# A change to a kernel

A Trainium2 kernel in raw Bass. Each change is traced through the code before it is run; then its result is given, and at the end why.

## The inputs

From the reference program:

~~~python
D_MODEL = 1024
BATCH = 1
SEQ = 512
DEPTH = 1
DEC_BATCH = 8
DEC_SEQ = 1
PAST_LEN = 1024
PAGE_SIZE = 128
MIX_WIDTH = D_MODEL
MLA_WIDTH = D_MODEL // 2
POOL_WIDTH = MIX_WIDTH - MLA_WIDTH
MLA_HEADS = 4
V_HEAD = MLA_WIDTH // MLA_HEADS
QK_NOPE = 128
QK_ROPE = 64
Q_LORA = 384
KV_LORA = 256
MLA_SCALE = (QK_NOPE + QK_ROPE) ** -0.5
Q_BLOCK = 128
POOL_WINDOWS = (2, 4, 8, 16)
POOL_GROUPS = len(POOL_WINDOWS)
POOL_GROUP_W = POOL_WIDTH // POOL_GROUPS
POOL_STATE = max(POOL_WINDOWS) - 1
N_MEM = 256
MEM_HEADS = 4
MEM_HEAD_DIM = D_MODEL // MEM_HEADS
MEM_SCALE = MEM_HEAD_DIM ** -0.5
D_FF = -(-8 * D_MODEL // (3 * 256)) * 256
IN_WIDTH = Q_LORA + KV_LORA + QK_ROPE + POOL_WIDTH
ROPE_THETA = 10000.0
EPS = 1e-6
kernel_name = "hymba_mla_pool_memxattn_step"
~~~

The reference program's inputs, by name, type and shape:

~~~text
x_prompt: float32 [1, 512, 1024]
x_sample: float32 [8, 1, 1024]
mem_prompt: float32 [1, 256, 1024]
cache_kv_latent: float32 [1, 80, 128, 256]
cache_k_rope: float32 [1, 80, 128, 64]
cache_pool: float32 [1, 8, 15, 512]
cache_mem_k: float32 [1, 8, 256, 4, 256]
cache_mem_v: float32 [1, 8, 256, 4, 256]
page_table: int32 [8, 8]
norm_mix: float32 [1, 1024]
w_in: float32 [1, 1024, 1216]
q_norm: float32 [1, 384]
w_uq: float32 [1, 384, 768]
kv_norm: float32 [1, 256]
w_uk: float32 [1, 256, 4, 128]
w_uv: float32 [1, 256, 4, 128]
w_pool: float32 [1, 4, 128, 128]
pool_scale: float32 [1, 512]
w_out: float32 [1, 1024, 1024]
norm_x: float32 [1, 1024]
mem_norm: float32 [1, 1024]
w_xq: float32 [1, 1024, 1024]
w_mk: float32 [1, 1024, 1024]
w_mv: float32 [1, 1024, 1024]
w_xo: float32 [1, 1024, 1024]
norm_ffn: float32 [1, 1024]
w_gate: float32 [1, 1024, 2816]
w_up: float32 [1, 1024, 2816]
w_down: float32 [1, 2816, 1024]
norm_final: float32 [1024]
~~~

## The kernel

This version passes the check below. Parts that the changes do not touch are left out, as marked.

~~~python
from contextlib import ExitStack
import numpy as np
import concourse.bass as bass
from concourse import mybir
F32 = mybir.dt.float32
F32R = mybir.dt.float32r
I32 = mybir.dt.int32
ALU = mybir.AluOpType
ACT = mybir.ActivationFunctionType
AX = mybir.AxisListType.X
P = 128
D = 1024
KD = D // P
TP = 512
NB = 8
T = TP + NB
TH = T // 2
HALF = [(0, TH), (TH, T)]
PROMPT = [(0, TH), (TH, TP)]
NH = 4
QL, KVL, RP, PW = 384, 256, 64, 512
NOPE = 128
QH = NOPE + RP
KQ = QL // P
PAGE, NPG = 128, 8
NPHYS = 80
TPP = PAGE * NPG // P
NMEM = 256
MD = 256
FF = 2816
NF = FF // P
WINDOWS = (2, 4, 8, 16)
NST = 15
EPS = 1e-6
MLA_SCALE = float(QH) ** -0.5
MEM_SCALE = float(MD) ** -0.5
BIG = -3.0e38
G_MIX, G_X, G_FFN, G_FIN, G_MEM, G_PS, G_Q, G_KV = 0, 8, 16, 24, 32, 40, 44, 47
NG = 49
NC_CONST = 3 * P + 2 * T + 4 * 16
RAW, SPL = 2, 3
RING = 6
S_IN = 0
S_UQ = S_IN + 10
S_POOL = S_UQ + 3
S_UV = S_POOL + 1
S_OUT = S_UV + 1
S_MK = S_OUT + KD
S_MV = S_MK + KD
S_XQ = S_MV + KD
S_XO = S_XQ + KD
S_FFN = S_XO + KD
S_DOWN = S_FFN + 2 * NF
DPART = [(0, 8), (8, 16), (16, 22)]
NSLOT = S_DOWN + 3 * KD
class Order:
    def __init__(self, keys):
        self.at = {k: n for n, k in enumerate(keys)}
        assert len(self.at) == len(keys)
    def __getitem__(self, key):
        return self.at[key]
def units():
    return [(h, i) for h in range(NH) for i in range(4)]
# ... lines 64 to 219 left out
ROOTS = ["n1", "nq", "nkv", "mem", "nx", "nf", "nz"]
def in_value(m, f):
    if m < 3:
        return ("cq", m, f)
    if m < 5:
        return ("ckv", m - 3, f)
    return ("krx", f) if m == 5 else ("up", m - 6, f)
BY_LOW = ("wuk", "py", "ql", "pt", "uv", "pv", "uvs", "mt", "cpt", "cpv")
BY_VALUE = {
# ... lines 229 to 234 left out
def build(nc, a, consts, outs):
    (y_p, y_s, o_kvp, o_krp, o_poolp, o_mk, o_mv, o_kvs, o_krs, o_pools) = outs
    BANK, VAL, SPLIT = Order(bank_order()), Order(val_order()), Order(split_order())
    ctx = ExitStack()
    with ctx:
        base = -(-nc.sbuf_base // 64) * 64
        RB = T * 4
        where = {"at": base}
        def take(n):
            at = where["at"]
            where["at"] = at + -(-n // 32) * 32
            assert where["at"] <= nc.sbuf_usable_end, where["at"]
            return at
        def at(name, shape, dt, offset):
            return nc.alloc_sbuf_tensor_at(name, [P] + shape, dt, offset=offset)
        def keep(name, shape, dt=F32):
            return at(name, shape, dt, take(4 * int(np.prod(shape))))
        xT = keep("xT", [KD, T])
# ... lines 253 to 255 left out
        ident = keep("ident", [P])
        perm = keep("perm", [P])
        mask = keep("mask", [P])
        rcnt = keep("rcnt", [4, 16])
        ones = keep("ones", [P])
        gT = keep("gT", [64])
        rstd = keep("rstd", [T])
# ... lines 263 to 270 left out
        cols = keep("cols", [8, NB, NH])
        diag = keep("diag", [NB * NH])
        osv = keep("osv", [2, NH, NB])
        ps_ = keep("ps_", [4, NB])
        page_ids = keep("page_ids", [NB * NPG], I32)
        b0 = take(16 * RB)
        B_hi = at("B_hi", [KD, T], F32R, b0)
        B_lo = at("B_lo", [KD, T], F32R, b0 + KD * RB)
# ... lines 279 to 281 left out
        g0 = where["at"]
# ... lines 283 to 285 left out
        rope_s = keep("rope_s", [T])
        cT = keep("cT", [2, T])
        kr = keep("kr", [T])
        cT_hi = keep("cT_hi", [2, TP], F32R)
        cT_lo = keep("cT_lo", [2, TP], F32R)
        kr_hi = keep("kr_hi", [TP], F32R)
        kr_lo = keep("kr_lo", [TP], F32R)
        cn_hi = keep("cn_hi", [4, KVL], F32R)
        cn_lo = keep("cn_lo", [4, KVL], F32R)
        wuk_hi = keep("wuk_hi", [NH, KVL], F32R)
        wuk_lo = keep("wuk_lo", [NH, KVL], F32R)
        cp_T = at("cp_T", [4, NB * NST], F32, a0 + 4 * RB)
        o_cq = take(6 * RB)
        cqg_hi = at("cqg_hi", [3, T], F32R, o_cq)
        cqg_lo = at("cqg_lo", [3, T], F32R, o_cq + 3 * RB)
        PT_hi = at("PT_hi", [4, TP], F32R, o_cq)
        prob = at("prob", [2, TP], F32, o_cq + 4 * TP * 4)
        o_ring = take(20480)
        c_ring = at("c_ring", [2, TPP, KVL], F32, o_ring)
        r_ring = at("r_ring", [2, TPP, RP], F32, o_ring + 16384)
        x_nat = at("x_nat", [5, D], F32, o_ring)
        up = at("up", [4, NST + T], F32, o_ring)
        ws1 = at("ws1", [NST + T], F32, o_ring + 8576)
        ws2 = at("ws2", [NST + T], F32, o_ring + 10720)
        pm = at("pm", [T], F32, o_ring + 12864)
# ... lines 311 to 317 left out
        o_b1, o_b2, o_b3 = b0, b0 + 4 * RB, b0 + 12 * RB
# ... lines 319 to 330 left out
        smp_nat = at("smp_nat", [KVL + RP], F32, o_b3 + 5120)
        us_nat = at("us_nat", [PW], F32, g0)
        ut_nat = at("ut_nat", [PW], F32, g0 + RB)
        cTs = at("cTs", [2, 2, TPP, P], F32, b0)
        rTs = at("rTs", [2, TPP // 2, P], F32, b0 + 16384)
        Dm = at("Dm", [NB, TPP, NH], F32, b0 + 20480)
        Pm = at("Pm", [NB, TPP, NH], F32, b0 + 21504)
# ... lines 338 to 374 left out
        ps = ctx.enter_context(nc.psum_tensor("ps", [P, 8, 512], F32))
        accS, accO = ps[:, 6], ps[:, 7]
        def sem(name):
            return ctx.enter_context(nc.semaphore(name))
# ... lines 379 to 384 left out
        hi, lo = sem("hi"), sem("lo")
# ... lines 386 to 388 left out
        consts_in, gains_in, x_in, wuk_in, cp_in, rope_in, ids_in, mem_in = (
            sem(n) for n in ("consts_in", "gains_in", "x_in", "wuk_in", "cp_in", "rope_in", "ids_in", "mem_in"))
        ones_set, pads_set = sem("ones_set"), sem("pads_set")
        winsum = sem("winsum")
        c_in = [sem(f"c_in{i}") for i in range(2)]
        c_used = [sem(f"c_used{i}") for i in range(2)]
        kv_in = [sem(f"kv_in{i}") for i in range(K3)]
        v_used = sem("v_used")
        mem_sq = sem("mem_sq")
# ... lines 398 to 400 left out
        stored = sem("stored")
        kv_st = sem("kv_st")
        y_st = [sem(f"y_st{i}") for i in range(2)]
        def gain(row):
            return gT[:, row:row + 1]
        def full(eng, key):
            n = BANK[key]
            eng.wait_ge(bank_full[n % RING], n // RING + 1)
            return ps[:, n % RING]
        own_frees = [0] * RING
        free_count = {}
        for n, key in enumerate(bank_order()):
            if key[0] not in BY_LOW and key[0] not in BY_VALUE:
                own_frees[n % RING] += 1
                free_count[key] = own_frees[n % RING]
        def freed(eng, key):
            if key[0] in BY_LOW:
                eng.wait_ge(lo, SPLIT[key] + 1)
            elif key[0] in BY_VALUE:
                eng.wait_ge(val, VAL[BY_VALUE[key[0]](*key[1:])] + 1)
            else:
                eng.wait_ge(bank_free[BANK[key] % RING], free_count[key])
        def frees(ins, key):
            assert key in free_count
            ins.then_inc(bank_free[BANK[key] % RING], 1)
        w_in, w_uq, w_uv = a["w_in"][0], a["w_uq"][0], a["w_uv"][0]
        def columns(w, c0, k0=0, k1=KD, n=P):
            return w[k0 * P:k1 * P, c0:c0 + n].rearrange("(k p) n -> p k n", p=P)
        slots = []
        def slot(k, n, parts):
            slots.append((k, n, parts))
# ... lines 432 to 480 left out
        def pieces(s):
            n = slots[s][0] * slots[s][1]
            return [(0, n // 2), (n // 2, n)]
        def w(s, k, c0=0, n=P):
            o = k * slots[s][1] + c0
            return whi[:, s % SPL, o:o + n], wlo[:, s % SPL, o:o + n]
        block = ctx.enter_context(nc.Block())
        @block.sync
        def _(sp):
            def load_w(s):
                if s >= RAW:
                    sp.wait_ge(w_lo, 2 * (s - RAW + 1))
                k, n, parts = slots[s]
                view = wraw[:, s % RAW, 0:k * n].rearrange("p (k n) -> p k n", k=k)
                for c0, width, src in parts:
                    sp.dma_start(view[:, :, c0:c0 + width], src).then_inc(w_loaded[s % RAW], 16)
            c = 0
            for t, n in ((ident, P), (perm, P), (mask, P)):
                sp.dma_start(t[:, :], consts[:, c:c + n]).then_inc(consts_in, 16)
                c += n
            row = 0
            for name, n in (("norm_mix", 8), ("norm_x", 8), ("norm_ffn", 8), ("norm_final", 8), ("mem_norm", 8),
                            ("pool_scale", 4), ("q_norm", 3), ("kv_norm", 2)):
                g = a[name] if name == "norm_final" else a[name][0]
                sp.dma_start(gains[row:row + n, :], g.rearrange("(c p) -> c p", p=P)).then_inc(gains_in, 16)
                row += n
            sp.dma_start(x_nat[0:NB, 4, :], a["x_sample"].rearrange("b t d -> (b t) d")).then_inc(x_in, 16)
# ... lines 508 to 512 left out
            sp.dma_start(cp_nat[0:NB * NST, :], a["cache_pool"][0].rearrange("b t c -> (b t) c")).then_inc(cp_in, 16)
            sp.dma_start(rope_c[:, :], consts[:, c:c + T]).then_inc(rope_in, 16)
            sp.dma_start(rope_s[:, :], consts[:, c + T:c + 2 * T]).then_inc(rope_in, 16)
            sp.dma_start(rcnt[:, :, :], consts[:, c + 2 * T:].rearrange("p (g n) -> p g n", g=4)).then_inc(rope_in, 16)
            sp.dma_start(page_ids[0:1, :], a["page_table"].rearrange("(o b) i -> o (b i)", o=1)).then_inc(ids_in, 16)
            sp.dma_start(o_pools[0, :, 0:NST - 1, :], a["cache_pool"][0, :, 1:NST, :]).then_inc(stored, 16)
            for s in range(2, S_OUT + 3):
                load_w(s)
            kv_pages = a["cache_kv_latent"][0].rearrange("n (p j) r -> n p j r", j=TPP)
            kr_pages = a["cache_k_rope"][0].rearrange("n (p j) r -> n p j r", j=TPP)
            sp.wait_ge(ids_in, 16)
            sp.wait_ge(lo, SPLIT["pm", 3] + 1)
            full(sp, ("ut",))
            for keys in (True, False):
                with sp.Fori(0, NB // 2) as it:
                    for u in range(2):
                        sp.wait_ge(c_used[u], it + (0 if keys else NB // 2))
                        for i in range(NPG):
                            page = sp.value_load(page_ids[0:1, bass.ds(it * 2 * NPG + (u * NPG + i), 1)],
                                                 min_val=0, max_val=NPHYS - 1)
                            rows = slice(16 * i, 16 * i + 16)
                            sp.dma_start(c_ring[rows, u, :, :],
                                         kv_pages[bass.ds(page, 1)].rearrange("o p j r -> (o p) j r")).then_inc(c_in[u], 16)
                            if keys:
                                sp.dma_start(r_ring[rows, u, :, :],
                                             kr_pages[bass.ds(page, 1)].rearrange("o p j r -> (o p) j r")).then_inc(c_in[u], 16)
            sp.wait_ge(lo, SPLIT["uvs",] + 1)
            for t in range(2):
                sp.dma_start(m_nat[:, t, :], a["mem_prompt"][0, t * P:(t + 1) * P, :]).then_inc(mem_in, 16)
# ... lines 542 to 544 left out
            for n in range(2 * NB):
# ... lines 546 to 549 left out
                src = a["cache_mem_k" if n < NB else "cache_mem_v"][0, n % NB]
                sp.dma_start(kv_ring[:, n % K3, :, :], src.rearrange("(p m) h d -> p m (h d)", m=2)).then_inc(kv_in[n % K3], 16)
            for s in range(S_XO + 2, NSLOT):
                load_w(s)
            sp.wait_ge(stored, 16 * 7)
            sp.wait_ge(kv_st, 32)
            sp.wait_ge(y_st[0], 48)
            sp.wait_ge(y_st[1], 32)
        @block.gpsimd
        def _(gp):
            steps, done = [0], [0]
            def step(ins):
                steps[0] += 1
                ins.then_inc(gp_step, 1)
                gp.wait_ge(gp_step, steps[0])
            gp.memset(ones[:, :], 1.0).then_inc(ones_set, 1)
            gp.wait_ge(ones_set, 1)
            def squares(norm, src, chunks, at_):
                prev = {"n1": None, "nq": "n1", "nkv": "nq", "nx": "nkv", "nf": "nx", "nz": "nf"}[norm]
                for c in range(chunks):
                    for f in (0, 1):
                        if norm == "n1":
                            gp.wait_ge(val, VAL["x1", c] + 1 if f == 0 else VAL["xs1",] + 1)
                        else:
                            gp.wait_ge(val, VAL[src, c, f] + 1)
                        if c == 0 and prev:
                            full(gp, ("ssq", prev, f))
                        c0, c1 = HALF[f]
                        x = at_(c)[:, c0:c1]
                        if c == 0:
                            step(gp.tensor_tensor(acc[:, c0:c1], x, x, ALU.mult))
                        else:
                            step(gp.tensor_tensor(sq[:, :], x, x, ALU.mult))
                            ins = gp.tensor_tensor(acc[:, c0:c1], acc[:, c0:c1], sq[:, :], ALU.add)
                            if c == chunks - 1:
                                ins.then_inc(sums, 1)
                                done[0] += 1
                                gp.wait_ge(sums, done[0])
                            else:
                                step(ins)
            squares("n1", "x1", KD, lambda c: xT[:, c, :])
            full(gp, ("in", 0, 0))
            gp.memset(up[:, :, 0:NST], 0.0).then_inc(pads_set, 1)
            gp.wait_ge(pads_set, 1)
            squares("nq", "cq", 3, lambda c: cq[:, c, :])
            squares("nkv", "ckv", 2, lambda c: cT[:, c, :])
            full(gp, ("in", 9, 1))
            for i, t in enumerate((qr_hi, qr_lo)):
                for h in range(NH):
                    r0 = RP * (1 - h % 2)
                    gp.memset(t[r0:r0 + RP, h, :].bitcast(F32), 0.0).then_inc(pads_set, 1)
                    gp.wait_ge(pads_set, NH * i + h + 2)
            for g in range(4):
                gp.wait_ge(val, VAL["up", g, 1] + 1)
                if g:
                    gp.wait_ge(val, VAL["pm", g - 1] + 1)
                src = up[:, g, :]
                n = NST + T
                for lvl in range(g + 1):
# ... lines 609 to 611 left out
                    if lvl == g:
                        ins.then_inc(winsum, 1)
                        gp.wait_ge(winsum, g + 1)
                    else:
                        step(ins)
                    src = dst
            squares("nx", "xo1", KD, lambda c: xT[:, c, :])
            squares("nf", "xo2", KD, lambda c: xT[:, c, :])
            squares("nz", "xo3", KD, lambda c: xT[:, c, :])
        @block.scalar
        def _(act):
            splits = [0]
            def split_w(s):
                if s >= NSLOT:
                    return
                act.wait_ge(w_loaded[s % RAW], landed[s])
                if s >= SPL:
                    used(act, s - SPL)
                for c0, c1 in pieces(s):
                    act.activation(whi[:, s % SPL, c0:c1], wraw[:, s % RAW, c0:c1], ACT.Copy).then_inc(w_hi, 1)
            def high(key, dst, src, scale=1.0):
                assert SPLIT[key] == splits[0], key
                splits[0] += 1
                act.activation(dst, src, ACT.Copy, scale=scale).then_inc(hi, 1)
            def after(key):
                act.wait_ge(val, VAL[key] + 1)
            def stage(key, dst, src):
                frees(act.activation(dst, src, ACT.Copy), key)
            def roots(norm, t):
                after(("ms", norm) if norm == "mem" else ("ms", norm, 1))
                act.activation(t, t, ACT.Sqrt).then_inc(root, 1)
# ... lines 643 to 701 left out
            for t in range(4):
                freed(act, ("ct", t))
                high(("cn", t), cn_hi[:, t, :], c_nat[:, t, :])
            act.dma_start(o_kvp[0, 0].rearrange("(t p) r -> p t r", p=P), c_nat[:, :, :]).then_inc(stored, 16)
            freed(act, ("kt",))
            act.dma_start(o_krp[0, 0].rearrange("(t p) r -> p t r", p=P), kr_nat[:, :, :]).then_inc(stored, 16)
            freed(act, ("smp",))
            act.dma_start(o_kvs[0].rearrange("b t r -> (b t) r"), smp_nat[0:NB, 0:KVL]).then_inc(stored, 16)
            act.dma_start(o_krs[0].rearrange("b t r -> (b t) r"), smp_nat[0:NB, KVL:KVL + RP]).then_inc(stored, 16)
            freed(act, ("us",))
            act.dma_start(o_pools[0, :, NST - 1, :], us_nat[0:NB, :]).then_inc(stored, 16)
            freed(act, ("ut",))
            act.dma_start(o_poolp[0, 0], ut_nat[0:NST, :]).then_inc(stored, 16)
            for r in (0, 1):
                high(("ql", 0, r), ql_hi[:, r, :], full(act, ("ql", 0, r)))
            split_w(S_UV + 2)
            us = units()
            def exps(n):
                h, i = us[n]
                b = full(act, ("s", h, i))
                after(("negm", h, i))
                frees(act.activation(prob[:, n % 2, 0:(i + 1) * P], b[:, 0:(i + 1) * P], ACT.Exp,
                                     bias=stat[:, 1, n % 2:n % 2 + 1], scale=MLA_SCALE,
                                     accum_out=stat[:, 2, n % 2:n % 2 + 1]), ("s", h, i))
# ... lines 726 to 746 left out
            after(("dif",))
            act.activation(Pm[:, :, :, :], Dm[:, :, :, :], ACT.Exp, scale=MLA_SCALE).then_inc(s_exp, 1)
            act.activation(cols[:, 5], cols[:, 4], ACT.Exp, scale=MLA_SCALE).then_inc(s_exp, 1)
            after(("osum",))
            high(("osum",), ols_hi[:, :, :, :], osv[:, :, :, :])
# ... lines 752 to 798 left out
            def cexps(h):
                after(("cnegm", h))
                for ip in (0, 1):
                    b = full(act, ("cs", h, ip))
                    for i in (0, 1):
                        c = 2 * ip + i
                        ins = act.activation(Pc[:, h % 2, ip, i, :], b[:, i * NMEM:(i + 1) * NMEM], ACT.Exp,
                                             bias=cstat[:, 1, h % 2, c:c + 1], scale=MEM_SCALE,
                                             accum_out=cstat[:, 2, h % 2, c:c + 1])
                    frees(ins, ("cs", h, ip))
# ... lines 809 to 852 left out
        def _(dve):
            steps, splits, vals = [0], [0], [0]
            def step(ins):
                steps[0] += 1
                ins.then_inc(dve_step, 1)
                dve.wait_ge(dve_step, steps[0])
            def value(key, ins):
                assert VAL[key] == vals[0], key
                vals[0] += 1
                ins.then_inc(val, 1)
            def own(key):
                dve.wait_ge(val, VAL[key] + 1)
            def settle():
                dve.wait_ge(val, vals[0])
                if splits[0]:
                    dve.wait_ge(lo, splits[0])
            def rest(dst, src, high, g=None):
                if g is None:
                    return dve.tensor_tensor(dst, src, high.bitcast(F32), ALU.subtract)
                return dve.scalar_tensor_tensor(dst, src, g, high.bitcast(F32), ALU.mult, ALU.subtract)
            def low(key, dst, src, high, g=None):
                assert SPLIT[key] == splits[0], key
                splits[0] += 1
                dve.wait_ge(hi, SPLIT[key] + 1)
                rest(dst, src, high, g).then_inc(lo, 1)
            def split_w(s):
                if s >= NSLOT:
                    return
                for i, (c0, c1) in enumerate(pieces(s)):
                    dve.wait_ge(w_hi, 2 * s + i + 1)
                    rest(wlo[:, s % SPL, c0:c1], wraw[:, s % RAW, c0:c1], whi[:, s % SPL, c0:c1]).then_inc(w_lo, 1)
            def inverse_rms(norm, width, dst):
                for f, (c0, c1) in enumerate(HALF):
                    b = full(dve, ("ssq", norm, f))
                    value(("ms", norm, f), dve.tensor_scalar(dst[:, c0:c1], b[:, 0:TH], 1.0 / width, EPS, ALU.mult, ALU.add))
                dve.wait_ge(root, ROOTS.index(norm) + 1)
                step(dve.reciprocal(dst[:, :], dst[:, :]))
            def add_residual(key, out_key, m, f):
                c0, c1 = HALF[f]
                b = full(dve, key)
                settle()
                ins = dve.tensor_tensor(xT[:, m, c0:c1], b[:, 0:TH], xT[:, m, c0:c1], ALU.add)
                value(out_key, ins)
            def scaled(key, dst, r, f, out_key):
                c0, c1 = HALF[f]
                b = full(dve, key)
                settle()
                ins = dve.tensor_tensor(dst, b[:, 0:TH], r[:, c0:c1], ALU.mult)
                value(out_key, ins)
# ... lines 902 to 913 left out
            low(("x1", KD - 1), B_lo[:, KD - 1, 0:TP], xT[:, KD - 1, 0:TP], B_hi[:, KD - 1, 0:TP], gain(G_MIX + KD - 1))
            dve.wait_ge(hi, SPLIT["xs1",] + 1)
            for c in range(KD - 1):
                rest(B_lo[:, c, TP:T], xT[:, c, TP:T], B_hi[:, c, TP:T], gain(G_MIX + c))
# ... lines 918 to 924 left out
            def rope(x, dst, rot_key, f, out_key):
                c0, c1 = HALF[f]
                b = full(dve, rot_key)
                settle()
                dve.tensor_tensor(tmp[:, 0, :], x[:, c0:c1], rope_c[:, c0:c1], ALU.mult)
                frees(dve.tensor_tensor(tmp[:, 1, :], b[:, 0:TH], rope_s[:, c0:c1], ALU.mult), rot_key)
                freed(dve, rot_key)
                value(out_key, dve.tensor_tensor(dst[:, c0:c1], tmp[:, 0, :], tmp[:, 1, :], ALU.add))
            for m in range(10):
# ... lines 934 to 949 left out
                if m == 6:
                    dve.wait_ge(rope_in, 48)
                    for f, (c0, c1) in enumerate(PROMPT):
                        rope(krx, kr, ("rotk", f), f, ("kr", f))
# ... lines 954 to 990 left out
                value(("pm", g), dve.scalar_tensor_tensor(pm[:, TP:T], ps_[:, 0, :], 1.0 / win, x[:, TP:T], ALU.mult, ALU.subtract))
                low(("pm", g), pm_lo[g][:, :], pm[:, :], pm_hi[g][:, :])
            split_w(S_POOL + 2)
            for g in range(4):
# ... lines 995 to 997 left out
                if g < 2:
# ... lines 999 to 1004 left out
                    for f, (c0, c1) in enumerate(HALF):
                        dve.wait_ge(hi, SPLIT["qr", g, f] + 1)
                        rest(qr_lo[0:RP, 2 * g, c0:c1], qx[0:RP, g, c0:c1], qr_hi[0:RP, 2 * g, c0:c1])
                        low(("qr", g, f), qr_lo[RP:P, 2 * g + 1, c0:c1], qx[RP:P, g, c0:c1], qr_hi[RP:P, 2 * g + 1, c0:c1])
# ... lines 1009 to 1012 left out
            own(("qls",))
            def over_heads(x):
                return x.unsqueeze(2).to_broadcast([P, NB, NH])
            dve.tensor_tensor(cols[:, 0], qls[:, 0].rearrange("p h b -> p b h"), over_heads(cT[:, 0, TP:T]), ALU.mult)
            dve.tensor_tensor(cols[:, 1], qls[:, 1].rearrange("p h b -> p b h"), over_heads(cT[:, 1, TP:T]), ALU.mult)
            step(dve.tensor_tensor(cols[:, 2], qrs[:, :, 0, :], over_heads(kr[:, TP:T]), ALU.mult))
            step(dve.tensor_tensor(cols[:, 0], cols[:, 0], cols[:, 1], ALU.add))
            value(("sprod",), dve.tensor_tensor(cols[:, 0], cols[:, 0], cols[:, 2], ALU.add))
            for r in (0, 1):
                low(("ql", 0, r), ql_lo[:, r, :], full(dve, ("ql", 0, r)), ql_hi[:, r, :])
            split_w(S_UV + 2)
            us = units()
            def maxes(n):
                h, i = us[n]
                b = full(dve, ("s", h, i))
                settle()
                step(dve.tensor_tensor(b[:, i * P:(i + 1) * P], b[:, i * P:(i + 1) * P], mask[:, :], ALU.add))
                step(dve.reduce_max(stat[:, 0, n % 2:n % 2 + 1], b[:, 0:(i + 1) * P], AX))
                value(("negm", h, i), dve.tensor_scalar(stat[:, 1, n % 2:n % 2 + 1], stat[:, 0, n % 2:n % 2 + 1],
                                                        -MLA_SCALE, None, ALU.mult))
            maxes(0)
            dve.wait_ge(stored, 16 * 7)
            for n, (h, i) in enumerate(us):
                if n + 1 < len(us):
# ... lines 1037 to 1054 left out
                    frees(dve.tensor_copy(cols[:, 1].rearrange("p b h -> p (b h)"), full(dve, ("snew",))[:, 0:NB * NH]), ("snew",))
            low(("uv", NH - 1), A_lo[:, NH - 1, 0:TP], full(dve, ("uv", NH - 1)), A_hi[:, NH - 1, 0:TP])
            for b in range(NB):
                for k in (2, 3):
                    frees(dve.tensor_copy(cTs[:, b % 2, 1, 4 * (k - 2):4 * (k - 2) + 4, :],
                                          full(dve, ("tb", b, k)).rearrange("p (j t) -> p j t", j=4)), ("tb", b, k))
            for u in (0, 1):
                dve.wait_ge(c_used[u], NB // 2)
            def column_max(S, n, mxt, mxb, mx_key, diag_key):
                value(mx_key, dve.tensor_reduce(cols[:, 3], S.rearrange("p b j h -> p b h j"), AX, ALU.max))
                b = full(dve, mxt)
                ins = dve.reduce_max(cols[0:NB * NH, 2].rearrange("p b h -> p (b h)")[:, 0:1], b[0:NB * NH, 0:P], AX)
                frees(ins, mxt)
                freed(dve, mxt)
                value(diag_key, dve.tensor_scalar(diag[0:NB * NH, :], ident[0:NB * NH, 0:NB * NH],
                                                  cols[0:NB * NH, 2].rearrange("p b h -> p (b h)")[:, 0:1], None, ALU.mult))
                b = full(dve, mxb)
                frees(dve.tensor_copy(cols[:, 3].rearrange("p b h -> p (b h)"), b[:, 0:NB * NH]), mxb)
                freed(dve, mxb)
            def inner(x, n):
                return x.unsqueeze(2).to_broadcast([P, NB, n, NH])
            S = accS[:, 0:NB * TPP * NH].rearrange("p (b j h) -> p b j h", b=NB, j=TPP)
# ... lines 1077 to 1090 left out
            value(("pnorm",), dve.tensor_tensor(Pm[:, :, :, :], Pm[:, :, :, :], inner(cols[:, 7], TPP), ALU.mult))
            own(("pnorm",))
            for r in (0, 1):
                step(dve.tensor_tensor(osv[:, r].rearrange("p h b -> p b h"), cols[:, 5], over_heads(cT[:, r, TP:T]), ALU.mult))
            for u in (0, 1):
                dve.wait_ge(c_used[u], NB)
            O = accO[:, 0:2 * NB * NH].rearrange("p (r b h) -> p r h b", r=2, b=NB)
            for r in (0, 1):
                ins = dve.tensor_tensor(osv[:, r], O[:, r], osv[:, r], ALU.add)
# ... lines 1100 to 1105 left out
            for m in range(KD):
# ... lines 1107 to 1111 left out
                if m == 1:
# ... lines 1113 to 1118 left out
                    for k in range(4):
                        b = full(dve, ("mt", k))
                        dve.wait_ge(hi, SPLIT["mt", k] + 1)
                        rest(mT_lo[:, 2 * k, :], b[:, 0:NMEM], mT_hi[:, 2 * k, :], gain(G_MEM + 2 * k))
                        low(("mt", k), mT_lo[:, 2 * k + 1, :], b[:, NMEM:2 * NMEM], mT_hi[:, 2 * k + 1, :],
                            gain(G_MEM + 2 * k + 1))
            def rows(n):
                if n >= 4:
                    c = slice((n % 4) * 2 * P, (n % 4 + 1) * 2 * P)
                    low(("mn", n), mvn_lo[:, :, c], kv_nat[:, :, c], mvn_hi[:, :, c])
# ... lines 1129 to 1147 left out
            def cmaxes(h):
                for ip in (0, 1):
                    b = full(dve, ("cs", h, ip)).rearrange("p (i m) -> p i m", i=2)
                    step(dve.reduce_max(cstat[:, 0, h % 2, 2 * ip:2 * ip + 2], b, AX))
                value(("cnegm", h), dve.tensor_scalar(cstat[:, 1, h % 2, :], cstat[:, 0, h % 2, :], -MEM_SCALE, None, ALU.mult))
# ... lines 1153 to 1225 left out
        def _(pe):
            uses, order = [0], bank_order()
            def out(key):
                n = BANK[key]
                assert n == uses[0], key
                uses[0] += 1
                if n >= RING:
                    freed(pe, order[n - RING])
                return ps[:, n % RING]
            def filled(ins, key):
                ins.then_inc(bank_full[BANK[key] % RING], 1)
            def after(key):
                pe.wait_ge(val, VAL[key] + 1)
            def split(key):
                pe.wait_ge(lo, SPLIT[key] + 1)
            def weights(s):
                pe.wait_ge(w_lo, 2 * (s + 1))
            def mm3(dst, left, right, first, last):
                pe.matmul(dst, left[0], right[0], start=first, stop=False)
                pe.matmul(dst, left[0], right[1], start=False, stop=False)
                return pe.matmul(dst, left[1], right[0], start=False, stop=last)
            def tile(key, s, rights, c0=0, n=TH, chunks=None):
                b = out(key)
                for k, right in enumerate(rights):
                    ins = mm3(b[:, 0:n], w(s, k, c0), right, k == 0, k == len(rights) - 1)
                filled(ins, key)
                return ins
            def sum_squares(norm, order):
                for f, (c0, c1) in enumerate(HALF):
                    pe.wait_ge(sums, 2 * order + f + 1)
                    key = ("ssq", norm, f)
                    filled(pe.matmul(out(key)[:, 0:TH], ones[:, :], acc[:, c0:c1], start=True, stop=True), key)
# ... lines 1258 to 1346 left out
            def latent_queries(h):
                for r in (0, 1):
                    filled(mm3(out(("ql", h, r)), (wuk_hi[:, h, r * P:(r + 1) * P], wuk_lo[:, h, r * P:(r + 1) * P]),
                               (A_hi[:, h, 0:TP], A_lo[:, h, 0:TP]), True, True), ("ql", h, r))
            def scores(h, i):
                q, n = slice(i * P, (i + 1) * P), (i + 1) * P
                b = out(("s", h, i))[:, 0:n]
                split(("ql", h, 1))
                for r in (0, 1):
                    mm3(b, (ql_hi[:, r, q], ql_lo[:, r, q]), (cT_hi[:, r, 0:n], cT_lo[:, r, 0:n]), r == 0, False)
                filled(mm3(b, (qr_hi[:, h, q], qr_lo[:, h, q]), (kr_hi[:, 0:n], kr_lo[:, 0:n]), False, True), ("s", h, i))
            def values(h):
                split(("pt", h, 3))
                for r in (0, 1):
                    b = out(("pv", h, r))
                    for j in range(4):
                        ins = mm3(b[:, j * P:TP], (cn_hi[:, j, r * P:(r + 1) * P], cn_lo[:, j, r * P:(r + 1) * P]),
                                  (PT_hi[:, j, j * P:TP], PT_lo[:, j, j * P:TP]), j == 0, j == 3)
                    filled(ins, ("pv", h, r))
            def up_values(h):
                split(("pv", h, 1))
                b = out(("uv", h))
                for r in (0, 1):
                    ins = mm3(b, w(S_UV, r, h * P), (ol_hi[:, r, :], ol_lo[:, r, :]), r == 0, r == 1)
                filled(ins, ("uv", h))
# ... lines 1372 to 1392 left out
                    values(h)
            up_values(NH - 1)
            def turn(b):
                u = b % 2
                pe.wait_ge(c_in[u], 16 * 2 * NPG * (b // 2 + 1))
                for k in range(4):
                    r, j0 = k // 2, 4 * (k % 2)
                    dst = out(("tb", b, k))
                    for j in range(4):
                        ins = pe.transpose(dst[:, j * P:(j + 1) * P], c_ring[:, u, j0 + j, r * P:(r + 1) * P], ident[:, :])
                    filled(ins, ("tb", b, k))
                dst = out(("tb", b, 4))
                for j in range(4):
                    ins = pe.transpose(dst[:, j * P:(j + 1) * P],
                                       r_ring[:, u, 2 * j:2 * j + 2, :].rearrange("p a r -> p (a r)"), ident[:, :])
                filled(ins, ("tb", b, 4))
            def past_scores(b):
                u = b % 2
                for k in range(5):
                    freed(pe, ("tb", b, k))
                for j in range(TPP):
                    c = (b * TPP + j) * NH
                    for r in (0, 1):
                        pe.matmul(accS[:, c:c + NH], cTs[:, u, r, j, :], qls[:, r, :, b],
                                  start=(b == 0 and j == 0 and r == 0), stop=False, skip_group_check=True)
                    if j % 2:
                        c -= NH
                        ins = pe.matmul(accS[:, c:c + 2 * NH], rTs[:, u, j // 2, :],
                                        qrs[:, b, :, :].rearrange("p a h -> p (a h)"),
                                        start=False, stop=(b == NB - 1 and j == TPP - 1), skip_group_check=True)
                ins.then_inc(c_used[u], 1)
            turn(0)
            for b in range(NB):
                if b + 1 < NB:
                    turn(b + 1)
                past_scores(b)
            def softmax_sums(mxt, mx, mxb, dg, tot, total):
                b = out(mxt)
                after(mx)
                filled(pe.transpose(b[0:NB * NH, 0:P], cols[:, 3].rearrange("p b h -> p (b h)"), ident[:, :]), mxt)
                b = out(mxb)
                after(dg)
                filled(pe.matmul(b[:, 0:NB * NH], ones[0:NB * NH, :], diag[0:NB * NH, :], start=True, stop=True), mxb)
                b = out(tot)
                after(total)
                filled(pe.matmul(b[:, 0:NB * NH], ones[:, :], cols[:, 6].rearrange("p b h -> p (b h)"), start=True, stop=True), tot)
            softmax_sums(("mxt",), ("mx",), ("mxb",), ("diag",), ("tot",), ("sum",))
            after(("pnorm",))
            for b in range(NB):
                u = b % 2
                pe.wait_ge(c_in[u], 16 * 2 * NPG * (NB // 2) + 16 * NPG * (b // 2 + 1))
                for r in (0, 1):
                    c = (r * NB + b) * NH
                    for j in range(TPP):
                        ins = pe.matmul(accO[:, c:c + NH], c_ring[:, u, j, r * P:(r + 1) * P], Pm[:, b, j, :],
                                        start=(b == 0 and r == 0 and j == 0), stop=(b == NB - 1 and r == 1 and j == TPP - 1),
                                        skip_group_check=True)
                ins.then_inc(c_used[u], 1)
            split(("osum",))
            b = out(("uvs",))
            for h in range(NH):
# ... lines 1454 to 1457 left out
            A = lambda c0, c1: [(A_hi[:, k, c0:c1], A_lo[:, k, c0:c1]) for k in range(KD)]
            B = lambda c0, c1: [(B_hi[:, k, c0:c1], B_lo[:, k, c0:c1]) for k in range(KD)]
            for m in range(KD):
# ... lines 1461 to 1463 left out
                if m == 1:
                    after(("memn",))
                    for k in range(4):
# ... lines 1467 to 1471 left out
                        filled(ins, ("mt", k))
            def rows(n):
                b = out(("mn", n))
                for i in (0, 1):
                    freed(pe, ("mm", 2 * n + i))
                    for t in (0, 1):
                        ins = pe.transpose(b[:, (2 * t + i) * P:(2 * t + i + 1) * P],
                                           kv_T[:, (2 * n + i) % 4, t * P:(t + 1) * P], ident[:, :])
                filled(ins, ("mn", n))
# ... lines 1481 to 1500 left out
            def mem_scores(h):
                for ip in (0, 1):
                    b = out(("cs", h, ip))
                    for i in (0, 1):
                        q = slice((2 * ip + i) * P, (2 * ip + i + 1) * P)
                        for dc in (0, 1):
                            c = 2 * h + dc
                            ins = mm3(b[:, i * NMEM:(i + 1) * NMEM], (q_hi[:, c, q], q_lo[:, c, q]),
                                      (mkT_hi[:, c, :], mkT_lo[:, c, :]), dc == 0, dc == 1)
                    filled(ins, ("cs", h, ip))
            def spread(b):
                for k in (0, 1):
                    freed(pe, ("qt", k))
                    key = ("qb", b, k)
                    filled(pe.matmul(out(key), ident[0:NB, b:b + 1].to_broadcast([NB, P]), q_nat[0:NB, k * 512:(k + 1) * 512],
                                     start=True, stop=True), key)
# ... lines 1517 to 1591 left out
_INS = ["x_prompt", "x_sample", "mem_prompt", "cache_kv_latent", "cache_k_rope", "cache_pool", "cache_mem_k",
# ... lines 1593 to 1595 left out
_OUTS = [(1, TP, D), (NB, 1, D), (1, 1, TP, KVL), (1, 1, TP, RP), (1, 1, NST, PW), (1, 1, NMEM, NH, MD),
         (1, 1, NMEM, NH, MD), (1, NB, 1, KVL), (1, NB, 1, RP), (1, NB, NST, PW)]
def constants():
    f = np.float32
    perm = np.zeros((P, P), f)
# ... lines 1601 to 1603 left out
    mask = np.where(k <= q, f(0), f(BIG))
# ... lines 1605 to 1608 left out
    cos, sin = np.cos(ang).astype(f), np.sin(ang).astype(f)
    rcnt = np.ones((4, 16), f)
    for g, win in enumerate(WINDOWS):
        rcnt[g] = f(1) / np.minimum(win, np.arange(16) + 1).astype(f)
    rcnt = np.broadcast_to(rcnt.reshape(1, 64), (P, 64))
    return np.ascontiguousarray(np.concatenate(
        [np.eye(P, dtype=f), perm, mask, np.concatenate([cos] * 4), np.concatenate([-sin, sin] * 2), rcnt], 1, dtype=f))
def kernel(**inputs):
    import concourse.bacc as _bacc
    from concourse.bass_utils import run_bass_kernel_spmd as _run
    nc = _bacc.Bacc("TRN2", target_bir_lowering=False, num_devices=1)
    arrays, aps = {}, {}
    for name in _INS:
        x = np.ascontiguousarray(inputs[name])
        arrays[f"in_{name}_dram"] = x
        aps[name] = nc.dram_tensor(f"in_{name}_dram", x.shape, mybir.dt.from_np(x.dtype), kind="ExternalInput").ap()
    table = constants()
    arrays["in_consts_dram"] = table
    consts = nc.dram_tensor("in_consts_dram", table.shape, F32, kind="ExternalInput").ap()
    outs = [nc.dram_tensor(f"out_{i}_dram", shape, F32, kind="ExternalOutput").ap() for i, shape in enumerate(_OUTS)]
    build(nc, aps, consts, outs)
    r = _run(nc, [arrays], core_ids=[0])
    return tuple(r.results[0][f"out_{i}_dram"] for i in range(len(_OUTS)))
~~~

## The check

Each version is built for the chip and then run in the instruction-level simulator with its race detector on. The run must end, and the outputs must be finite and agree with the reference within bounds. A version can fail by a data race, a semaphore race, a deadlock, NaN or inf, wrong values, a read of memory that it has not written, or a refusal by the build. The simulator fills memory that was never written with NaN and refuses most reads of bytes that still belong to an earlier tile.

## Change 1, to the kernel above

~~~diff
--- before.py
+++ after.py
@@ -5,6 +5,7 @@
 F32 = mybir.dt.float32
 F32R = mybir.dt.float32r
 I32 = mybir.dt.int32
+U32 = mybir.dt.uint32
 ALU = mybir.AluOpType
 ACT = mybir.ActivationFunctionType
 AX = mybir.AxisListType.X
@@ -37,7 +38,7 @@
 BIG = -3.0e38
 G_MIX, G_X, G_FFN, G_FIN, G_MEM, G_PS, G_Q, G_KV = 0, 8, 16, 24, 32, 40, 44, 47
 NG = 49
-NC_CONST = 3 * P + 2 * T + 4 * 16
+NC_CONST = 3 * P + 2 * T + 4 * 16 + 1
 RAW, SPL = 2, 3
 RING = 6
 S_IN = 0
@@ -256,7 +257,9 @@
         ident = keep("ident", [P])
         perm = keep("perm", [P])
         mask = keep("mask", [P])
-        rcnt = keep("rcnt", [4, 16])
+        small = keep("small", [4 * 16 + 1])
+        rcnt = small[:, 0:4 * 16].rearrange("p (g n) -> p g n", g=4)
+        row_in_page = small[:, 4 * 16:]
         ones = keep("ones", [P])
         gT = keep("gT", [64])
         rstd = keep("rstd", [T])
@@ -272,7 +275,9 @@
         diag = keep("diag", [NB * NH])
         osv = keep("osv", [2, NH, NB])
         ps_ = keep("ps_", [4, NB])
-        page_ids = keep("page_ids", [NB * NPG], I32)
+        page_ids = keep("page_ids", [NB], I32)
+        row_ids = keep("row_ids", [NB], U32)
+        own_c = keep("own_c", [2, NB])
         b0 = take(16 * RB)
         B_hi = at("B_hi", [KD, T], F32R, b0)
         B_lo = at("B_lo", [KD, T], F32R, b0 + KD * RB)
@@ -286,12 +291,15 @@
         rope_s = keep("rope_s", [T])
         cT = keep("cT", [2, T])
         kr = keep("kr", [T])
+        o_keys = where["at"]
         cT_hi = keep("cT_hi", [2, TP], F32R)
         cT_lo = keep("cT_lo", [2, TP], F32R)
         kr_hi = keep("kr_hi", [TP], F32R)
         kr_lo = keep("kr_lo", [TP], F32R)
+        o_cn = where["at"]
         cn_hi = keep("cn_hi", [4, KVL], F32R)
         cn_lo = keep("cn_lo", [4, KVL], F32R)
+        o_wuk = where["at"]
         wuk_hi = keep("wuk_hi", [NH, KVL], F32R)
         wuk_lo = keep("wuk_lo", [NH, KVL], F32R)
         cp_T = at("cp_T", [4, NB * NST], F32, a0 + 4 * RB)
@@ -301,8 +309,6 @@
         PT_hi = at("PT_hi", [4, TP], F32R, o_cq)
         prob = at("prob", [2, TP], F32, o_cq + 4 * TP * 4)
         o_ring = take(20480)
-        c_ring = at("c_ring", [2, TPP, KVL], F32, o_ring)
-        r_ring = at("r_ring", [2, TPP, RP], F32, o_ring + 16384)
         x_nat = at("x_nat", [5, D], F32, o_ring)
         up = at("up", [4, NST + T], F32, o_ring)
         ws1 = at("ws1", [NST + T], F32, o_ring + 8576)
@@ -331,6 +337,12 @@
         smp_nat = at("smp_nat", [KVL + RP], F32, o_b3 + 5120)
         us_nat = at("us_nat", [PW], F32, g0)
         ut_nat = at("ut_nat", [PW], F32, g0 + RB)
+        CB, RPB = TPP * KVL * 4, TPP * RP * 4
+        c_at = [o_ring, o_ring + CB, g0, o_wuk, o_keys, o_b3, o_cn, o_cq]
+        r_at = [o_ring + 2 * CB, o_ring + 2 * CB + RPB, g0 + CB, o_keys + CB, o_keys + CB + RPB, o_cq + CB,
+                o_cq + CB + RPB, o_ring + 2 * CB]
+        past_c = [at(f"past_c{b}", [TPP, KVL], F32, c_at[b]) for b in range(NB)]
+        past_r = [at(f"past_r{b}", [TPP, RP], F32, r_at[b]) for b in range(NB)]
         cTs = at("cTs", [2, 2, TPP, P], F32, b0)
         rTs = at("rTs", [2, TPP // 2, P], F32, b0 + 16384)
         Dm = at("Dm", [NB, TPP, NH], F32, b0 + 20480)
@@ -390,8 +402,11 @@
             sem(n) for n in ("consts_in", "gains_in", "x_in", "wuk_in", "cp_in", "rope_in", "ids_in", "mem_in"))
         ones_set, pads_set = sem("ones_set"), sem("pads_set")
         winsum = sem("winsum")
-        c_in = [sem(f"c_in{i}") for i in range(2)]
-        c_used = [sem(f"c_used{i}") for i in range(2)]
+        rows_known = sem("rows_known")
+        c_in = [sem(f"c_in{b}") for b in range(NB)]
+        own_set = sem("own_set")
+        past_scored = sem("past_scored")
+        past_mixed = sem("past_mixed")
         kv_in = [sem(f"kv_in{i}") for i in range(K3)]
         v_used = sem("v_used")
         mem_sq = sem("mem_sq")
@@ -513,29 +528,14 @@
             sp.dma_start(cp_nat[0:NB * NST, :], a["cache_pool"][0].rearrange("b t c -> (b t) c")).then_inc(cp_in, 16)
             sp.dma_start(rope_c[:, :], consts[:, c:c + T]).then_inc(rope_in, 16)
             sp.dma_start(rope_s[:, :], consts[:, c + T:c + 2 * T]).then_inc(rope_in, 16)
-            sp.dma_start(rcnt[:, :, :], consts[:, c + 2 * T:].rearrange("p (g n) -> p g n", g=4)).then_inc(rope_in, 16)
-            sp.dma_start(page_ids[0:1, :], a["page_table"].rearrange("(o b) i -> o (b i)", o=1)).then_inc(ids_in, 16)
+            sp.dma_start(small[:, :], consts[:, c + 2 * T:]).then_inc(rope_in, 16)
+            for i in range(NPG):
+                rows = slice(i * P // NPG, (i + 1) * P // NPG)
+                sp.dma_start(page_ids[rows, :], a["page_table"][:, i:i + 1].rearrange("b o -> o b")
+                             .to_broadcast([P // NPG, NB]), allow_slow_non_contiguous=True).then_inc(ids_in, 16)
             sp.dma_start(o_pools[0, :, 0:NST - 1, :], a["cache_pool"][0, :, 1:NST, :]).then_inc(stored, 16)
             for s in range(2, S_OUT + 3):
                 load_w(s)
-            kv_pages = a["cache_kv_latent"][0].rearrange("n (p j) r -> n p j r", j=TPP)
-            kr_pages = a["cache_k_rope"][0].rearrange("n (p j) r -> n p j r", j=TPP)
-            sp.wait_ge(ids_in, 16)
-            sp.wait_ge(lo, SPLIT["pm", 3] + 1)
-            full(sp, ("ut",))
-            for keys in (True, False):
-                with sp.Fori(0, NB // 2) as it:
-                    for u in range(2):
-                        sp.wait_ge(c_used[u], it + (0 if keys else NB // 2))
-                        for i in range(NPG):
-                            page = sp.value_load(page_ids[0:1, bass.ds(it * 2 * NPG + (u * NPG + i), 1)],
-                                                 min_val=0, max_val=NPHYS - 1)
-                            rows = slice(16 * i, 16 * i + 16)
-                            sp.dma_start(c_ring[rows, u, :, :],
-                                         kv_pages[bass.ds(page, 1)].rearrange("o p j r -> (o p) j r")).then_inc(c_in[u], 16)
-                            if keys:
-                                sp.dma_start(r_ring[rows, u, :, :],
-                                             kr_pages[bass.ds(page, 1)].rearrange("o p j r -> (o p) j r")).then_inc(c_in[u], 16)
             sp.wait_ge(lo, SPLIT["uvs",] + 1)
             for t in range(2):
                 sp.dma_start(m_nat[:, t, :], a["mem_prompt"][0, t * P:(t + 1) * P, :]).then_inc(mem_in, 16)
@@ -593,6 +593,11 @@
             gp.wait_ge(pads_set, 1)
             squares("nq", "cq", 3, lambda c: cq[:, c, :])
             squares("nkv", "ckv", 2, lambda c: cT[:, c, :])
+            gp.wait_ge(ids_in, 16 * NPG)
+            gp.wait_ge(rope_in, 16 * 3)
+            gp.tensor_scalar(row_ids[:, :], page_ids[:, :], float(PAGE // TPP), row_in_page[:, 0:1],
+                             ALU.mult, ALU.add).then_inc(rows_known, 1)
+            gp.wait_ge(rows_known, 1)
             full(gp, ("in", 9, 1))
             for i, t in enumerate((qr_hi, qr_lo)):
                 for h in range(NH):
@@ -615,6 +620,30 @@
                     else:
                         step(ins)
                     src = dst
+            c_rows = a["cache_kv_latent"][0].rearrange("n (p j) r -> (n p) (j r)", j=TPP)
+            r_rows = a["cache_k_rope"][0].rearrange("n (p j) r -> (n p) (j r)", j=TPP)
+            for b in range(NB):
+                if b == 0:
+                    gp.wait_ge(lo, SPLIT["pm", 3] + 1)
+                    full(gp, ("ut",))
+                elif b == 2:
+                    gp.wait_ge(own_set, 1)
+                    gp.wait_ge(stored, 16 * 7)
+                    freed(gp, ("snew",))
+                elif b == 3:
+                    full(gp, ("ql", NH - 1, 1))
+                elif b == 4:
+                    full(gp, ("s", NH - 1, 3))
+                elif b == 5:
+                    full(gp, ("pv", NH - 1, 1))
+                if b == 3:
+                    full(gp, ("s", NH - 1, 3))
+                if b == NB - 1:
+                    full(gp, ("tb", 0, 4))
+                for dst, src in ((past_c[b], c_rows), (past_r[b], r_rows)):
+                    n = src.shape[1]
+                    gp.indirect_dma_start(dst.rearrange("p j r -> p (j r)") , None, src[:, :],
+                                          bass.IndirectOffsetOnAxis(row_ids[:, :][:, b:b + 1], 0)).then_inc(c_in[b], 16)
             squares("nx", "xo1", KD, lambda c: xT[:, c, :])
             squares("nf", "xo2", KD, lambda c: xT[:, c, :])
             squares("nz", "xo3", KD, lambda c: xT[:, c, :])
@@ -1018,6 +1047,7 @@
             step(dve.tensor_tensor(cols[:, 2], qrs[:, :, 0, :], over_heads(kr[:, TP:T]), ALU.mult))
             step(dve.tensor_tensor(cols[:, 0], cols[:, 0], cols[:, 1], ALU.add))
             value(("sprod",), dve.tensor_tensor(cols[:, 0], cols[:, 0], cols[:, 2], ALU.add))
+            dve.tensor_copy(own_c[:, :, :], cT[:, :, TP:T]).then_inc(own_set, 1)
             for r in (0, 1):
                 low(("ql", 0, r), ql_lo[:, r, :], full(dve, ("ql", 0, r)), ql_hi[:, r, :])
             split_w(S_UV + 2)
@@ -1058,8 +1088,7 @@
                 for k in (2, 3):
                     frees(dve.tensor_copy(cTs[:, b % 2, 1, 4 * (k - 2):4 * (k - 2) + 4, :],
                                           full(dve, ("tb", b, k)).rearrange("p (j t) -> p j t", j=4)), ("tb", b, k))
-            for u in (0, 1):
-                dve.wait_ge(c_used[u], NB // 2)
+            dve.wait_ge(past_scored, 1)
             def column_max(S, n, mxt, mxb, mx_key, diag_key):
                 value(mx_key, dve.tensor_reduce(cols[:, 3], S.rearrange("p b j h -> p b h j"), AX, ALU.max))
                 b = full(dve, mxt)
@@ -1091,9 +1120,8 @@
             value(("pnorm",), dve.tensor_tensor(Pm[:, :, :, :], Pm[:, :, :, :], inner(cols[:, 7], TPP), ALU.mult))
             own(("pnorm",))
             for r in (0, 1):
-                step(dve.tensor_tensor(osv[:, r].rearrange("p h b -> p b h"), cols[:, 5], over_heads(cT[:, r, TP:T]), ALU.mult))
-            for u in (0, 1):
-                dve.wait_ge(c_used[u], NB)
+                step(dve.tensor_tensor(osv[:, r].rearrange("p h b -> p b h"), cols[:, 5], over_heads(own_c[:, r, :]), ALU.mult))
+            dve.wait_ge(past_mixed, 1)
             O = accO[:, 0:2 * NB * NH].rearrange("p (r b h) -> p r h b", r=2, b=NB)
             for r in (0, 1):
                 ins = dve.tensor_tensor(osv[:, r], O[:, r], osv[:, r], ALU.add)
@@ -1393,18 +1421,17 @@
                     values(h)
             up_values(NH - 1)
             def turn(b):
-                u = b % 2
-                pe.wait_ge(c_in[u], 16 * 2 * NPG * (b // 2 + 1))
+                pe.wait_ge(c_in[b], 32)
                 for k in range(4):
                     r, j0 = k // 2, 4 * (k % 2)
                     dst = out(("tb", b, k))
                     for j in range(4):
-                        ins = pe.transpose(dst[:, j * P:(j + 1) * P], c_ring[:, u, j0 + j, r * P:(r + 1) * P], ident[:, :])
+                        ins = pe.transpose(dst[:, j * P:(j + 1) * P], past_c[b][:, j0 + j, r * P:(r + 1) * P], ident[:, :])
                     filled(ins, ("tb", b, k))
                 dst = out(("tb", b, 4))
                 for j in range(4):
                     ins = pe.transpose(dst[:, j * P:(j + 1) * P],
-                                       r_ring[:, u, 2 * j:2 * j + 2, :].rearrange("p a r -> p (a r)"), ident[:, :])
+                                       past_r[b][:, 2 * j:2 * j + 2, :].rearrange("p a r -> p (a r)"), ident[:, :])
                 filled(ins, ("tb", b, 4))
             def past_scores(b):
                 u = b % 2
@@ -1420,7 +1447,8 @@
                         ins = pe.matmul(accS[:, c:c + 2 * NH], rTs[:, u, j // 2, :],
                                         qrs[:, b, :, :].rearrange("p a h -> p (a h)"),
                                         start=False, stop=(b == NB - 1 and j == TPP - 1), skip_group_check=True)
-                ins.then_inc(c_used[u], 1)
+                if b == NB - 1:
+                    ins.then_inc(past_scored, 1)
             turn(0)
             for b in range(NB):
                 if b + 1 < NB:
@@ -1439,15 +1467,13 @@
             softmax_sums(("mxt",), ("mx",), ("mxb",), ("diag",), ("tot",), ("sum",))
             after(("pnorm",))
             for b in range(NB):
-                u = b % 2
-                pe.wait_ge(c_in[u], 16 * 2 * NPG * (NB // 2) + 16 * NPG * (b // 2 + 1))
                 for r in (0, 1):
                     c = (r * NB + b) * NH
                     for j in range(TPP):
-                        ins = pe.matmul(accO[:, c:c + NH], c_ring[:, u, j, r * P:(r + 1) * P], Pm[:, b, j, :],
+                        ins = pe.matmul(accO[:, c:c + NH], past_c[b][:, j, r * P:(r + 1) * P], Pm[:, b, j, :],
                                         start=(b == 0 and r == 0 and j == 0), stop=(b == NB - 1 and r == 1 and j == TPP - 1),
                                         skip_group_check=True)
-                ins.then_inc(c_used[u], 1)
+            ins.then_inc(past_mixed, 1)
             split(("osum",))
             b = out(("uvs",))
             for h in range(NH):
@@ -1611,8 +1637,9 @@
     for g, win in enumerate(WINDOWS):
         rcnt[g] = f(1) / np.minimum(win, np.arange(16) + 1).astype(f)
     rcnt = np.broadcast_to(rcnt.reshape(1, 64), (P, 64))
+    row = (np.arange(P) % (PAGE // TPP)).astype(f)[:, None]
     return np.ascontiguousarray(np.concatenate(
-        [np.eye(P, dtype=f), perm, mask, np.concatenate([cos] * 4), np.concatenate([-sin, sin] * 2), rcnt], 1, dtype=f))
+        [np.eye(P, dtype=f), perm, mask, np.concatenate([cos] * 4), np.concatenate([-sin, sin] * 2), rcnt, row], 1, dtype=f))
 def kernel(**inputs):
     import concourse.bacc as _bacc
     from concourse.bass_utils import run_bass_kernel_spmd as _run
~~~

### Trace

1. Hunks in order.
 - Constants: U32 is added and `NC_CONST` grows by 1.
 - `rcnt` becomes a view of `small` [65]; `row_in_page` is its last column.
 - `page_ids` shrinks to [NB]; `row_ids` [NB] and `own_c` [2,NB] are new.
 - Marks `o_keys`, `o_cn`, `o_wuk` are recorded. `c_ring`/`r_ring` go; `past_c[b]`/`past_r[b]` are laid over old buffers.
 - Semaphores: `c_in` becomes 8, `c_used` goes; `rows_known`, `own_set`, `past_scored`, `past_mixed` are new.
 - SP: `small` is loaded and 8 page-id DMAs are added; the page loops are removed.
 - GpSimd: a `tensor_scalar` makes `row_ids`, then 16 indirect gathers run.
 - DVE: `own_c` copy and new waits. PE: waits, operands and increments change. The host table gains `row`.

2. Index arithmetic. `TPP` = 128*8/128 = 8. DMA i fills partitions 16i to 16i+15 with `page_table[b, i]` for each b: source [8,1], rearranged to [1,8], broadcast to [16,8]. So `page_ids[p,b] = page_table[b, p//16]`. `row_ids = page*16 + p%16`, at most 79*16+15 = 1279. `c_rows` merges n and p into 80*16 = 1280 rows of 8*256 = 2048 floats. For p=0 this is row 0 of page 0; p=17 is row 1 of page 1; p=127 is row 15 of page 7. The removed loop put page i in rows 16i..16i+15 with the same (p j) split. fp32 is exact here. The layout agrees.

3. Constant columns. At the `small` load `c` = 3P, so `consts[:, c+2T:]` is 64+1 = 65 wide, matching `small`. `row` is [128,1] and is concatenated last. `rope_in` still gets three increments, and both `dve.wait_ge(rope_in, 48)` and `gp.wait_ge(rope_in, 16 * 3)` are full counts. `ids_in` gets 8*16 = 128, waited as `16 * NPG`. Every element of `page_ids` is written before the read; `rows_known` orders `row_ids` before the gathers.

4. Operands. The GpSimd `tensor_scalar` reads SBUF int32 with an fp32 [P,1] scalar and writes SBUF; no PSUM is touched. Indirect DMA from GpSimd is where the Trainium skill places gather work. Offsets are [128,1] and destinations [128, 2048] and [128, 512]. `dst.rearrange(...)` is called on the allocated tensor itself rather than on a slice; whether the handle has that method is a builder matter that no printed line decides.

5. Addresses: `CB` = 8192, `RPB` = 2048, `RB` = 2080.
 - `o_keys`: `cT_hi`, `cT_lo` are 4096 each = 8192 (c4); `kr_hi` at +8192 (r3); `kr_lo` at +10240 (r4).
 - `o_cn`: 4096+4096 = 8192 (c6). `o_wuk`: 8192 (c3).
 - `o_cq`: 12480 bytes; `PT_hi` 8192 (c7), `prob[0]` (r5), `prob[1]` (r6), ending at 12288.
 - `o_ring`: c0, c1, r0, r1 = 20480 exactly; r7 equals r0's place.
 - `o_b3` = b0+24960, c5 ends at b0+33152, inside 16*RB = 33280, above `Pm`'s end at b0+22528.
 - `g0`: c2 and r2 cover 10240 bytes.
 Past buffers overlap one another only in r0/r7. Space growth is negative (+32, -224, +32, +64).

6. b=0,1 gate: `lo` of `("pm", 3)` and `full` of `("ut",)`, the very conditions SP used for the same bytes. GpSimd's own window sums precede in its program and were waited through `winsum`/`step`. No missing order.

7. b=2: could `g0` still be in use? `us_nat` and `ut_nat` are read by stores; `stored` collects one SP and six ACT DMAs = 7*16, so 112 is complete. `own_set` follows `sprod` on DVE, after the query ropes, and `freed(gp, ("snew",))` is later still. Lines 283-285 are left out, so the exact tenants are not known, though `us_nat` there implies an early-dead one. `cT`, if reached, is no longer needed: the late read moved to `own_c`. `kr`'s printed late reader is the `cols[:, 2]` product, stepped before `own_set`.

8. b=3 and 4: `full` of `("ql", 3, 1)` means every printed `wuk_hi/lo` prompt read ended; sample latent queries precede `own(("qls",))`, hence `own_set`. `full` of `("s", 3, 3)` ends all score reads of `cT_hi/lo` and `kr_hi/lo`, as PE matmuls complete in program order per the Trainium skill's TensorE page.

9. b=5,6: `full` of `("pv", 3, 1)` ends reads of `cn_hi/lo` and `PT_hi`; `prob` was transposed earlier, since `values` begins with `split(("pt", h, 3))`. Could `o_b3` hold something read after pv, such as `ol_hi`, which `up_values(3)` reads? Lines 319-330 are left out. `smp_nat` at `o_b3 + 5120` fits behind `c_nat` 4096 plus `kr_nat` 1024; the stores of all three are covered by `stored`. DVE's `dve.wait_ge(stored, 16 * 7)` just before the loop that makes `PT_lo` suggests `PT_lo` (8192) as the next tenant, for which the pv gate is right. Nothing printed shows a conflict.

10. b=7: r7 overwrites r0 after `full(gp, ("tb", 0, 4))`, the last transposes reading `past_r[0]`. PE reaches `turn(0)` once `c_in[0]` is 32, set without any PE progress beyond earlier gates. `turn(7)` waits for `c_in[7]` much later. No cycle: none of GpSimd's gates through b=5 needs PE work from `turn(0)` on. `squares("nx")` waits behind the gathers, but those feed only post-attention work.

11. PE counts. Each `c_in[b]` has exactly two increments of 16, and the wait is 32, so no partial count can pass. The mixing loop has no wait, but every `turn(b)` ran before on the same engine. Nothing printed overwrites `past_c` before mixing: `m_nat` loads wait for `uvs`, which follows `osum`, which follows `past_mixed`.

12. Removed `c_used`: did it protect `cTs`? Copies for b+2 wait for tb of b+2, which PE fills after `past_scores(b)`; so `full` gives the order. `past_scored` rides on the last matmul of b=7 (j=7, odd branch), before DVE reads `accS`. `past_mixed` rides on the final `accO` matmul, after both r loops. Both replace the old waits.

13. `own_c` is read by DVE with no `own_set` wait. The Vector page warns that same-engine read-after-write needs a wait. The copy is followed by `maxes(0)`, whose `step` calls wait on completions of later instructions in the strict-FIFO engine; the copy is complete by then, well before the `osv` products. Closed by `dve.wait_ge(dve_step, steps[0])`.

14. Bank semaphores on GpSimd: `bank_full` is raised by PE in order, and `bank_free` is reused only after the preceding holder's free, so the counts name one event. `snew` has a printed `frees`, so its key is in `free_count`.

15. Weighing: no printed line gives a fault. The riskiest new access is the gather into `o_b3` for b=5, gated by `full(gp, ("pv", NH - 1, 1))`, with its late tenants partly unseen; next is `rearrange` on a handle. The forecast is a pass, the r7 reuse being closed by `full(gp, ("tb", 0, 4))`.

Verdict before the run: it passes the check (chance of passing: 75 in 100).

### Result

The version passed the check.

## Why change 1 passed

A near version failed with a data race:

~~~text
RaceCondition: Single-core race (core 0)
READ(up_97) without proper synchronization with prior op WRITE(past_c0_128) that updates c_in0 to 16, but this READ only waited on c_in0 >= 0. The prior op is SDMA packets on SWDGE queue 0 (qPoolDynamic) engines 0,1,2,3,4,5,6,7,8,9,10,11,12,13,14,15 (#0 on engine 0).
Prior Instruction I-681 :  PL DMACopy out=[dt.float32@past_c0_128_set:[[2048, 128], [1, 2048]]] in=[dt.float32@in_cache_kv_latent_dram_set:[[2048, 1280], [1, 2048]], dt.uint32@row_ids_73_set:[[8, 128], [1, 1]], R[Pool_last_index_679]] queue=qPoolDynamic mode=Copy oob_is_err=True cce_op=AluOpType.bypass single_packet=False ant_dge_precooked=False  update:S[c_in0]+=16
[cut]
~~~

From that version to this one:

~~~diff
--- before.py
+++ after.py
@@ -626,4 +626,5 @@
                 if b == 0:
                     gp.wait_ge(lo, SPLIT["pm", 3] + 1)
+                    full(gp, ("ut",))
                 elif b == 2:
                     gp.wait_ge(own_set, 1)
~~~

The weakest place is the first gather: `past_c0` starts at `o_ring`, the same bytes as `up`, and GpSimd writes it by DMA as soon as its gates open. Two lines guard it. `gp.wait_ge(lo, SPLIT["pm", 3] + 1)` covers the pooling work that ends in the last `pm` split. `full(gp, ("ut",))` waits for the bank `("ut",)` to be filled on PE.

The near version lacks only the second line. Its message names a read of `up` against the write of `past_c0` by I-681, a `qPoolDynamic` copy that updates `c_in0`; the reader "only waited on c_in0 >= 0". So a reader of `up` remained that the `pm` wait does not cover. The message's reader is cut off; likely it is a PE transpose of `up`, whose line is left out.

In the kernel before the change, the same pair stood on SP before the `c_ring` loads: `sp.wait_ge(lo, SPLIT["pm", 3] + 1)` and `full(sp, ("ut",))`. The change moves both to GpSimd, which now issues the DMA. The rule, from code and message: the issuing engine must wait, directly or through a later signal, for every reader of the old bytes on another engine before the DMA starts. No chip run is shown.

The trace in hindsight. The forecast was right. Step 6 decided it: it names both conditions at b=0 as the ones SP used for these bytes, though it does not say that `full` of `("ut",)` covers a separate reader of `up`. Step 15 ranked the b=5 gather riskiest; the near run shows the b=0 one breaking.

Step 13 holds but is loose where it says "The copy is followed by `maxes(0)`". The `low(("ql", 0, r), ...)` calls and `split_w(S_UV + 2)` come between; the later `step` waits still follow the copy.

Steps 7 and 9 rested partly on left-out lines, and step 9 guessed the tenant ("suggests `PT_lo`"). Step 4 left `dst.rearrange(...)` on the tensor itself open; the pass settles that it builds, and that the checker finds no conflict in `o_b3` or at `g0`.

To carry over. When a load into reused SBUF moves to another issuing engine, list every reader of the old buffer and check that the new engine waits for each, including a PE reader that a wait on the DVE split does not cover.
